# Forward pass of a four-layer hybrid attention and recurrent transformer

A Trainium2 kernel in raw Bass, and a series of changes to it. Each change is traced through the code, then its result is given.

Weights stream through the four-slot `ring`. PE consumes them through `linear`, or through `linear3`, which multiplies high and low halves prepared by a `Cut`. Working tensors are word ranges of the single SBUF tensor `big`, and their lifetimes are separated by `k.fence()` and by the fenced loops of `k.loop`. Each engine counts its finished `do` calls on a `done` semaphore; a mark is a value of that count, and `wait` skips a mark when the engine has already waited for that value or a later one. In the hybrid layers the recurrence runs as two `scan_group` generators, each with four PSUM banks and its own fourteen matrices in `mats`, and their steps are interleaved as the instructions are issued.

## The inputs

The reference program's inputs, by name, type and shape:

~~~text
x: float32 [1, 512, 1024]
p: float32 [2, 1, 512, 256]
positions: int32 [1, 512]
norm_mix_pre: float32 [2, 1024]
w_in: float32 [2, 1024, 6944]
att_sinks: float32 [2, 16]
w_o_att: float32 [2, 1024, 1024]
rw_mu: float32 [2, 3360]
rw_w0: float32 [2, 1024]
rw_w2: float32 [2, 64, 1024]
rw_a0: float32 [2, 1024]
rw_a2: float32 [2, 64, 1024]
rw_g2: float32 [2, 160, 1024]
rw_k_k: float32 [2, 1024]
rw_k_a: float32 [2, 1024]
rw_r_k: float32 [2, 16, 64]
rw_gn_w: float32 [2, 1024]
rw_gn_b: float32 [2, 1024]
w_o_rw: float32 [2, 1024, 1024]
w_out: float32 [2, 1024, 1024]
norm_mix_post: float32 [2, 1024]
norm_ffn_pre: float32 [2, 1024]
w_up: float32 [2, 1024, 5632]
conv_w: float32 [2, 3, 5632]
conv_b: float32 [2, 5632]
w_down: float32 [2, 2816, 1024]
norm_ffn_post: float32 [2, 1024]
w_ple: float32 [2, 256, 1024]
w_ple_gate: float32 [2, 1024, 1024]
norm_ple: float32 [2, 1024]
c_2: float32 [1, 1024]
ctx_2: float32 [1, 256, 1024]
c_ctx_2: float32 [1024]
ada_w_2: float32 [2, 1024, 6144]
ada_b_2: float32 [2, 6144]
norm1_g_2: float32 [2, 1024]
norm2_g_2: float32 [2, 1024]
ffn_w_gu_2: float32 [2, 1024, 5632]
ffn_w_down_2: float32 [2, 2816, 1024]
diff_w_in_2: float32 [1, 1024, 3072]
diff_w_out_2: float32 [1, 1024, 1024]
diff_q_norm_2: float32 [1, 64]
diff_k_norm_2: float32 [1, 64]
diff_lambda_q1_2: float32 [1, 64]
diff_lambda_k1_2: float32 [1, 64]
diff_lambda_q2_2: float32 [1, 64]
diff_lambda_k2_2: float32 [1, 64]
diff_subln_2: float32 [1, 128]
gqa_w_in_2: float32 [1, 1024, 1536]
gqa_w_out_2: float32 [1, 1024, 1024]
gqa_q_norm_2: float32 [1, 128]
gqa_k_norm_2: float32 [1, 128]
gla_w_in_2: float32 [0, 1024, 3072]
gla_gate_w1_fwd_2: float32 [0, 1024, 16]
gla_gate_w2_fwd_2: float32 [0, 16, 512]
gla_gate_b_fwd_2: float32 [0, 512]
gla_gate_w1_bwd_2: float32 [0, 1024, 16]
gla_gate_w2_bwd_2: float32 [0, 16, 512]
gla_gate_b_bwd_2: float32 [0, 512]
gla_out_norm_2: float32 [0, 256]
gla_w_out_2: float32 [0, 1024, 1024]
~~~

## The kernel

This version passes the check below. Parts that the changes do not touch are left out, as marked.

~~~python
from contextlib import ExitStack
import numpy as np
import concourse.bass as bass
import concourse.mybir as mybir
F32 = mybir.dt.float32
F32R = mybir.dt.float32r
I32 = mybir.dt.int32
ALU = mybir.AluOpType
ACT = mybir.ActivationFunctionType
AX_X = mybir.AxisListType.X
ET = mybir.EngineType
P = 128
D = 1024
DT = D // P
S = 512
CTX = 256
T2 = S + CTX
L = 2
PLE = 256
FFN = 2816
FT = FFN // P
NQH, NKVH, HD = 16, 4, 64
CH = 64
NCH = S // CH
EPS = 1e-6
GN_EPS = 64e-5
NEG = -1e30
LAM_INIT = 0.8 - 0.6 * float(np.exp(-0.3 * 0))
DECAY_C = float(np.exp(-0.5))
PIECE = 8
SLOTS = 4
N_HYB = 64 + 16 + 16 + 128 + 24 + 192 + 8 + 16 + 128 + 64 + 16 * FT + 8 * FT + 80
TURN = PIECE * SLOTS
PAD_HYB = -N_HYB % TURN
N_DIFF = 384 + 64 + 64 + 64 + 64 + 16 * FT + 8 * FT
N_GQA = 384 + 64 + 16 + 16 + 64 + 16 * FT + 8 * FT
N_TILES = L * (N_HYB + PAD_HYB) + N_DIFF + N_GQA
# ... lines 38 to 53 left out
CONST = {}
# ... lines 55 to 61 left out
NCONST = _at
class Loop:
    def __init__(self, name, n, var):
        self.name, self.n, self.var, self.open = name, n, var, True
class Counter:
    def __init__(self, k, name):
        self.k, self.name = k, name
        self.sem = k.nc.alloc_semaphore(name)
        self.const = 0
        k.counters.append(self)
    def now(self):
        return (self, self.const, tuple((lp, self.k.per.get((lp.name, self.name), 0)) for lp in self.k.loops))
class Engine:
    def __init__(self, k, eng, name, chain=True):
        self.k, self.eng, self.name, self.chain = k, eng, name, chain
        self.done = Counter(k, f"{name}_done")
        self.tick = k.nc.alloc_semaphore(f"{name}_tick")
        self.seen = {}
    def wait(self, *marks):
        regs, consts = [], []
        for m in marks:
            if m is None:
                continue
            if isinstance(m, list):
                for x in m:
                    self.wait(x)
                continue
            c, const, coefs = m
            open_ = []
            for lp, per in coefs:
                if lp.open:
                    if per:
                        open_.append((lp, per))
                else:
                    const += per * (lp.n - 1)
            if const <= 0 and not open_:
                continue
            key = (c.name, tuple(lp.name for lp, _ in open_))
            if self.seen.get(key, -1) >= const:
                continue
            self.seen[key] = const
            (regs if open_ else consts).append((c, const, open_))
        for c, const, open_ in regs:
            v = const
            for lp, per in open_:
                v = lp.var * per + v
            self.eng.wait_ge(c.sem, v)
            self.eng.sem_inc(self.tick, 1)
        for c, const, _ in consts:
            self.eng.wait_ge(c.sem, const)
    def do(self, fn, *args, w=(), **kw):
        if self.chain:
            self.wait(self.done.now())
        self.wait(*w) if isinstance(w, (list, tuple)) and not (len(w) == 3 and isinstance(w[0], Counter)) else self.wait(w)
        self.done.const += 1
        fn(*args, **kw).then_inc(self.done.sem, 1)
        return self.done.now()
    def dma(self, counter, dst, src, w=()):
        self.wait(*w) if isinstance(w, (list, tuple)) and not (len(w) == 3 and isinstance(w[0], Counter)) else self.wait(w)
        self.eng.dma_start(dst, src).then_inc(counter.sem, 16)
        counter.const += 16
        return counter.now()
class Kit:
# ... lines 125 to 133 left out
    def fence(self):
        marks = [e.done.now() for e in self.engines]
        for e in self.engines:
            e.wait(*[m for m in marks if m[0] is not e.done or e.chain])
    def note(self, name, mark):
        self.counted[("note", name)] = (mark[0].name, mark[1] - self.start[mark[0].name])
# ... lines 140 to 149 left out
    def loop(self, name, n, body, fenced=True):
        start = {c.name: c.const for c in self.counters}
        self.start = start
        with self.nc.Fori(0, n, engines=(ET.PE, ET.Activation, ET.DVE, ET.Pool)) as i:
            lp = Loop(name, n, i)
            self.loops.append(lp)
            for e in self.engines:
                e.seen = {}
            if fenced:
                self.fence()
            body(i)
        self.loops.pop()
        lp.open = False
        for c in self.counters:
            one = c.const - start.get(c.name, 0)
            self.counted[(name, c.name)] = one
            c.const = start.get(c.name, 0) + one * n
        for e in self.engines:
            e.seen = {}
        self.fence()
def program(nc, a, per, probe=None):
    k = Kit(nc, per)
    pe, act, dve, pool = k.pe, k.act, k.dve, k.pool
    V, A, G, T = nc.vector, nc.scalar, nc.gpsimd, nc.tensor
    ring = nc.alloc_sbuf_tensor("ring", [P, TURN, P], F32)
    big = nc.alloc_sbuf_tensor("big", [P, 44160], F32)
    con = nc.alloc_sbuf_tensor("con", [P, NCONST], F32)
    tab = nc.alloc_sbuf_tensor("tab", [P, 2, S], F32)
    par = nc.alloc_sbuf_tensor("par", [P, max(NC1, NC2)], F32)
    sml = nc.alloc_sbuf_tensor("sml", [P, 640], F32)
    ps = nc.alloc_psum_tensor("ps", [P, 8, 512], F32)
    x_spill = nc.dram_tensor("x_spill", [P, DT, S], F32)
    m_spill = nc.dram_tensor("m_spill", [P, DT, S], F32)
    h_spill = nc.dram_tensor("h_spill", [P, DT, S], F32)
    def region(at, *shape):
        n = int(np.prod(shape))
        assert at + n <= 44160, (at, shape)
        v = big[:, at:at + n]
        if len(shape) == 2:
            return v.rearrange("p (a b) -> p a b", b=shape[1])
        if len(shape) == 3:
            return v.rearrange("p (a b c) -> p a b c", b=shape[1], c=shape[2])
        return v
    rounded = {}
    def region_r(at, n, width):
        assert at + n * width <= 44160
        out = []
        for o in range(at, at + n * width, width):
            if (o, width) not in rounded:
                rounded[o, width] = nc.alloc_sbuf_tensor_at(f"rounded{o}_{width}", [P, width], F32R,
                                                            offset=nc.lookup_mloc(big).addr + 4 * o)
            out.append(rounded[o, width][:])
        return out
    X = region(0, DT, T2)
    def c_(name, w=None):
        return con[:, CONST[name]:CONST[name] + (w or 128)]
    def p1(name, j=0, w=1):
        return par[:, COLS1[name] + j:COLS1[name] + j + w]
    def p2(name, j=0, w=1):
        return par[:, COLS2[name] + j:COLS2[name] + j + w]
    full = [Counter(k, f"w_full{s}") for s in range(SLOTS)]
    freed = Counter(k, "w_freed")
    sp_tick = nc.alloc_semaphore("sp_tick")
    n_pieces = N_TILES // PIECE
    for s in range(SLOTS):
        nc.sync.dma_start(ring[:, s * PIECE:(s + 1) * PIECE, :], a["w"][s]).then_inc(full[s].sem, 16)
    with nc.sync.Fori(1, n_pieces // SLOTS) as turn:
        for s in range(SLOTS):
# ... lines 218 to 222 left out
    class Stream:
        pos = 0
    def w_tiles(n=1):
        at = Stream.pos % TURN
        first = at % PIECE == 0
        assert at // PIECE == (at + n - 1) // PIECE
        if first:
            full[at // PIECE].const += 16
            pe.wait(full[at // PIECE].now())
        Stream.pos += n
        return ring[:, at:at + n, :].rearrange("p a b -> p (a b)"), first
    def mm(out, lhsT, rhs, start, stop, first=False, w=()):
        pe.wait(*w)
        i = T.matmul(out, lhsT, rhs, start=start, stop=stop, skip_group_check=True)
        if first:
            i.then_inc(freed.sem, 1)
            freed.const += 1
    def mm_last(out, lhsT, rhs, start, stop, w=()):
        return pe.do(T.matmul, out, lhsT, rhs, start=start, stop=stop, skip_group_check=True, w=w)
    class Banks:
        def __init__(self, ids):
            self.ids, self.i = ids, 0
            self.read = {b: [] for b in ids}
        def take(self):
            b = self.ids[self.i % len(self.ids)]
            self.i += 1
            return b
    def spend(pos_pad):
        for _ in range(pos_pad):
            w, first = w_tiles()
            if first:
                mm(ps[:, 7, 0:2], w, c_("ident")[:, 0:2], True, True, first=True)
    def linear(n_out, kt, rhs, segs, evac, banks, ready):
        pe.wait(*ready)
        for n in range(n_out):
            bs = [banks.take() for _ in segs]
            pe.wait(*[banks.read[b] for b in bs])
            for q in range(kt):
                w, first = w_tiles()
                for si, (c0, cw) in enumerate(segs):
                    args = (ps[:, bs[si], 0:cw], w, rhs(q, c0, cw), q == 0, q == kt - 1)
                    if q == kt - 1 and si == len(segs) - 1:
                        assert not (first and si == 0)
                        mark = mm_last(*args)
                    else:
                        mm(*args, first=first and si == 0)
            r = evac(n, bs, mark)
            for b in bs:
                banks.read[b] = r
    class Cut:
        def __init__(self, at):
# ... lines 274 to 277 left out
            self.ahead = None
        def cut(self, piece):
            slot, i = piece % SLOTS, piece % 2
            full[slot].const += 16
# ... lines 282 to 286 left out
            self.ahead = piece + 1
        def tiles(self, n, more):
            at = Stream.pos % PIECE
            piece = Stream.pos // PIECE
            i = piece % 2
            first = at == 0
            if first:
                if self.ahead is None or self.ahead <= piece:
                    self.cut(piece)
                pe.wait(*self.ready[i])
                if more:
                    self.cut(piece + 1)
            assert at + n <= PIECE
            Stream.pos += n
            sl = slice(at * P, (at + n) * P)
            return self.hi[i][:, sl], self.lo[i][:, sl], first, (i if at + n == PIECE else None)
        def used(self, i, mark):
            if i is not None:
                self.free[i] = [mark]
    def linear3(n_out, kt, act_hi, act_lo, segs, evac, banks, cut, ready, more_after):
        for n in range(n_out):
            bs = [banks.take() for _ in segs]
            pe.wait(*[banks.read[b] for b in bs])
            for q in range(kt):
                more = more_after or (Stream.pos // PIECE + 1) * PIECE < cut_end[0]
                hi, lo, first, whole = cut.tiles(1, more)
                if n == 0:
                    pe.wait(ready(q))
                todo = [(si, w, x) for w, xs in ((hi, (act_hi, act_lo)), (lo, (act_hi,)))
                        for si in range(len(segs)) for x in xs]
                left = [sum(t[0] == si for t in todo) for si in range(len(segs))]
                for m_, (si, w, x) in enumerate(todo):
                    c0, cw = segs[si]
                    left[si] -= 1
                    args = (ps[:, bs[si], 0:cw], w, x(q, c0, cw), q == 0 and left[si] == 2,
                            q == kt - 1 and left[si] == 0)
                    if m_ == len(todo) - 1 and (q == kt - 1 or whole is not None):
                        mark = mm_last(*args)
                        cut.used(whole, mark)
                    else:
                        mm(*args, first=first and m_ == 0)
            r = evac(n, bs, mark)
            for b in bs:
                banks.read[b] = r
    cut_end = [0]
    def cut_up_to(tiles):
        cut_end[0] = Stream.pos + tiles
    def halves(n, raw, hi, lo, w=(), lo_engine=None):
        marks = []
        for j in range(n):
            h = act.do(A.copy, hi(j), raw(j), w=w)
            marks.append(dve.do(V.tensor_tensor, lo(j), raw(j), hi(j).bitcast(F32), ALU.subtract, w=[h, *w]))
        return marks
    def sum_sq(src, n, segs, ones, bank_of, sq, ready=()):
        marks = [None, None]
        for j in range(n):
# ... lines 343 to 350 left out
        return marks[(n - 1) % 2]
    def rsqrt(dst, src, eps, w=()):
        t = dve.do(V.tensor_scalar, dst, src, eps, None, ALU.add, w=w)
        t = act.do(A.activation, dst, dst, ACT.Sqrt, w=t)
        return dve.do(V.reciprocal, dst, dst, w=t)
# ... lines 356 to 372 left out
    def dump(name, ap):
        if probe and name in probe:
            k.fence()
            act.dma(dump_d, a["d_" + name], ap)
            act.wait(dump_d.now())
            act.do(A.copy, sml[:, 639:640], sml[:, 638:639])
            k.fence()
# ... lines 380 to 382 left out
    TWO_PI = 6.283185307179586
# ... lines 384 to 387 left out
    MAGIC = 12582912.0
# ... lines 389 to 400 left out
    COS, SIN = tab[:, 0, :], tab[:, 1, :]
    dump("tab", tab[:])
    def norm_to(dst, segs, gain, bank_of, tmp_at, shift=None):
        lo, wd = 0, sum(c for _, c in segs)
        sq = lambda i: region(tmp_at + i * wd, 1, wd)[:, 0, :]
# ... lines 406 to 409 left out
        for j in range(DT):
            for si, (c0, cw) in enumerate(segs):
                dve.do(V.scalar_tensor_tensor, dst[:, j, c0:c0 + cw], X[:, j, c0:c0 + cw], gain(j, si),
                       rs[:, c0:c0 + cw], ALU.mult, ALU.mult)
                if shift is not None:
                    dve.do(V.tensor_scalar, dst[:, j, c0:c0 + cw], dst[:, j, c0:c0 + cw], shift(j, si), None, ALU.add)
    def add_normed(Z, gain, bank, tmp_at, ready=()):
        sq = lambda i: region(tmp_at + i * S, 1, S)[:, 0, :]
        rs = sq(2)
        t = sum_sq(lambda j: Z[:, j, :], DT, SEG1, c_("ones_d"), [bank], sq, ready)
        rsqrt(rs, ps[:, bank, :], EPS, w=t)
        for j in range(DT):
# ... lines 422 to 424 left out
    def ffn_out(A_, Z, segs, banks):
        last = []
        def evac(n, bs, mark):
# ... lines 428 to 430 left out
            last[:] = r
            return r
        linear(DT, FT, lambda q, c0, cw: A_[:, q, c0:c0 + cw], segs, evac, banks, ())
        return last
    A1 = 10240
    H = region(6144, DT, S)
    TMP = A1 + 20480
    def hybrid(layer):
        act.dma(load_p, par[:, 0:NC1], a["par1"][bass.ds(layer, 1)].rearrange("a p c -> p (a c)"))
        for e in k.engines:
            e.wait(load_p.now())
        norm_to(H, SEG1, lambda j, si: p1("pre", j), [7], TMP)
        dump("h", H)
        k.fence()
        act.dma(st_x, x_spill.ap(), X[:, :, 0:S])
        hr = lambda q, c0, cw: H[:, q, c0:c0 + cw]
        Q, O, KK, VT = (region(A1, DT, S), region(A1 + 4096, DT, S), region(A1 + 8192, 2, S),
                        region(A1 + 9216, 4, 256))
        M = region(A1 + 12288, DT, S)
        banks = Banks([0, 1, 2, 3])
        rot_read = {4: [], 5: []}
        raw = [region(TMP + i * S, 1, S)[:, 0, :] for i in range(2)]
        t1 = [region(TMP + (2 + i) * S, 1, S)[:, 0, :] for i in range(2)]
        t2 = [region(TMP + (4 + i) * S, 1, S)[:, 0, :] for i in range(2)]
        done = {"raw": [[], []], "t1": [[], []]}
        def rope_to(dst):
            def evac(n, bs, mark):
                i = n % 2
                r = act.do(A.copy, raw[i], ps[:, bs[0], :], w=[mark, *done["raw"][i]])
                m = mm_last(ps[:, 4 + i, :], c_("rot_nx"), raw[i], True, True, w=[r, *rot_read[4 + i]])
                c = pool.do(G.tensor_tensor, t1[i], raw[i], COS, ALU.mult, w=[r, *done["t1"][i]])
                s = dve.do(V.tensor_tensor, t2[i], ps[:, 4 + i, :], SIN, ALU.mult, w=m)
                rot_read[4 + i] = [s]
                f = dve.do(V.tensor_tensor, dst[:, n, :], t1[i], t2[i], ALU.add, w=c)
                done["t1"][i] = [f]
                done["raw"][i] = [c, m]
                return [r]
            return evac
        linear(DT, DT, hr, SEG1, rope_to(Q), banks, [dve.done.now()])
        linear(2, DT, hr, SEG1, rope_to(KK), banks, ())
        pe.wait(*[banks.read[b] for b in banks.ids])
        for q in range(DT):
            w, first = w_tiles(2)
            for tt in range(4):
                args = (ps[:, tt, 0:256], H[:, q, tt * P:(tt + 1) * P], w, q == 0, q == DT - 1)
                if q == DT - 1:
                    m = mm_last(*args)
                else:
                    mm(*args, first=first and tt == 0)
        t = act.do(A.copy, VT, ps[:, 0:4, 0:256], w=m)
        dump("q", Q)
        k.fence()
        sc_read, pt_read = [], []
        Pb = [region(TMP + 1024 * (1 + i), 4, 256) for i in range(2)]
        PT = [region(TMP + 1024 * (3 + i), 4, 256) for i in range(2)]
        pt_used = [[], []]
        o_read = {6: [], 7: []}
        pb_used = [[], []]
        def scores(n, g):
            k0 = max(n - 1, 0) * P
            kw = (n + 1) * P - k0
            pe.wait(*sc_read)
            for hh in range(4):
                h = 4 * g + hh
                kr = 64 * (g % 2)
                qs = Q[64 * (h % 2):64 * (h % 2) + 64, h // 2, n * P:(n + 1) * P]
                ks = KD[h % 2][64 * (h % 2):64 * (h % 2) + 64, g, k0:k0 + kw]
                o = ps[:, hh % 2, (hh // 2) * 256 + 256 - kw:(hh // 2) * 256 + 256]
                if hh == 3:
                    return mm_last(o, qs, ks, True, True)
                mm(o, qs, ks, True, True)
        KDUP = region(TMP + 5120, 4, S)
        KD = (KDUP, KDUP)
        for g in range(4):
            src = KK[64 * (g % 2):64 * (g % 2) + 64, g // 2, :]
            for half in range(2):
                act.do(A.copy, KDUP[64 * half:64 * half + 64, g, :], src)
        k.fence()
        steps = [(n, g) for n in range(4) for g in range(4)]
        ready = {}
        Sb2 = [region(TMP + 7168 + 1024 * i, 4, 256) for i in range(2)]
        def span(n):
            kw = P if n == 0 else 256
            return kw, 256 - kw
        def softmax(it):
            n, g = steps[it]
            i = it % 2
            kw, lo = span(n)
            Sb = Sb2[i]
            mx, nm, sm, es = (sml[:, 16 * i + 4 * q:16 * i + 4 * q + 4] for q in range(4))
            band = con[:, CONST["band"] + lo:CONST["band"] + 256].unsqueeze(1).to_broadcast([P, 2, kw])
            for half in range(2):
                t = dve.do(V.tensor_tensor, Sb[:, 2 * half:2 * half + 2, lo:256],
                           ps[:, half, :].rearrange("p (h c) -> p h c", c=256)[:, :, lo:256], band, ALU.add,
                           w=[sc_mark[it], *s_used[i]])
            sc_read[:] = [t]
            dve.do(V.tensor_reduce, mx, Sb[:, :, lo:256], AX_X, ALU.max)
            sink = p1("sinks", 4 * g, 4)
            dve.do(V.scalar_tensor_tensor, mx, mx, HD ** -0.5, sink, ALU.mult, ALU.max)
            dve.do(V.tensor_scalar, nm, mx, -1.0, None, ALU.mult)
            t = dve.do(V.tensor_tensor, es, sink, mx, ALU.subtract)
            for hh in range(4):
                act.do(A.activation, Pb[i][:, hh, lo:256], Sb[:, hh, lo:256], ACT.Exp, bias=nm[:, hh:hh + 1],
                       scale=HD ** -0.5, accum_out=sm[:, hh:hh + 1], w=[t, *pb_used[i]])
            t = act.do(A.activation, es, es, ACT.Exp)
            s_used[i] = [t]
            return t
        def weigh(it, t):
            n, g = steps[it]
            i = it % 2
            kw, lo = span(n)
            sm, es = sml[:, 16 * i + 8:16 * i + 12], sml[:, 16 * i + 12:16 * i + 16]
            dve.do(V.tensor_tensor, sm, sm, es, ALU.add, w=t)
            t = dve.do(V.reciprocal, sm, sm)
            return pool.do(G.tensor_tensor, Pb[i][:, :, lo:256], Pb[i][:, :, lo:256],
                           sm.unsqueeze(2).to_broadcast([P, 4, kw]), ALU.mult, w=t)
        def turn(it):
            n, g = steps[it]
            i = it % 2
            kw, lo = span(n)
            pe.wait(ready[it], *pt_read)
            for hh in range(4):
                for b in range(kw // P):
# ... lines 554 to 568 left out
        def weighted_values(it):
            n, g = steps[it]
            i = it % 2
            kw, lo = span(n)
            bank = 6 + i
            pe.wait(*pt_read, *o_read[bank])
            for hh in range(4):
                half = hh % 2
                for b in range(kw // P):
                    vt = VT[:, (n if n == 0 else n - 1) + b, g * 64:(g + 1) * 64]
                    o = ps[64 * half:64 * half + 64, bank, (hh // 2) * P:(hh // 2 + 1) * P]
                    args = (o, vt, PT[i][:, 2 * (hh % 2) + hh // 2, b * P:(b + 1) * P], b == 0, b == kw // P - 1)
                    if hh == 3 and b == kw // P - 1:
                        m = mm_last(*args)
                    else:
                        mm(*args)
            pt_used[i] = [m]
            o_read[bank] = [act.do(A.copy, O[:, 2 * g:2 * g + 2, n * P:(n + 1) * P],
                                   ps[:, bank, 0:256].rearrange("p (a c) -> p a c", c=P), w=m)]
        sc_mark = {0: scores(*steps[0])}
        s_used = [[], []]
        for it in range(len(steps) + 1):
            if it < len(steps):
                t = softmax(it)
                if it + 1 < len(steps):
                    sc_mark[it + 1] = scores(*steps[it + 1])
            if it > 0:
                turn(it - 1)
            if it < len(steps):
                ready[it] = weigh(it, t)
            if it > 0:
                weighted_values(it - 1)
        dump("o", O)
        k.fence()
        gt = [region(TMP + i * S, 1, S)[:, 0, :] for i in range(2)]
        def gated(src, dst, extra=None):
            banks = Banks([0, 1, 2, 3])
            used = [[], []]
            for n in range(DT):
                i = n % 2
                def ev_gate(_, bs, mark):
                    return [act.do(A.activation, gt[i], ps[:, bs[0], :], ACT.Sigmoid, w=[mark, *used[i]])]
                def ev_y(_, bs, mark):
                    r = dve.do(V.tensor_tensor, dst[:, n, :] if extra is None else gt[i], ps[:, bs[0], :], gt[i],
                               ALU.mult, w=[mark, act.done.now()])
                    used[i] = [r]
                    if extra is not None:
                        used[i] = [dve.do(V.tensor_tensor, dst[:, n, :], gt[i], extra[:, n, :], ALU.add)]
                    return [r]
                linear(1, DT, hr, SEG1, ev_gate, banks, ())
                linear(1, DT, lambda q, c0, cw: src[:, q, c0:c0 + cw], SEG1, ev_y, banks, ())
        gated(O, M)
        dump("m", M)
        k.fence()
        act.dma(st_m, m_spill.ap(), M)
        LOW = region(A1 + 32256, 3, S)
        RKV = region(A1, 3 * DT, S)
        zb = [region(TMP + i * 520, 1, 520)[:, 0, :] for i in range(2)]
        dd = [region(TMP + 1040 + i * S, 1, S)[:, 0, :] for i in range(2)]
        for i in range(2):
            t = dve.do(V.memset, zb[i][:, 0:1], 0.0)
        act.wait(t)
        def shifted(dst, mu):
            used = [[], []]
            def evac(n, bs, mark):
                i = n % 2
                r = act.do(A.copy, zb[i][:, 1:S + 1], ps[:, bs[0], :], w=[mark, *used[i]])
                d = pool.do(G.tensor_tensor, dd[i], zb[i][:, 0:S], zb[i][:, 1:S + 1], ALU.subtract, w=[r, *used[i]])
                u = dve.do(V.scalar_tensor_tensor, dst(n), dd[i], mu(n), zb[i][:, 1:S + 1],
                           ALU.mult, ALU.add, w=d)
                used[i] = [u]
                return [r]
            return evac
        banks = Banks([0, 1, 2, 3])
        linear(3, DT, hr, SEG1, shifted(lambda n: LOW[:, n, :], lambda n: p1("mu_low", n)), banks, ())
        spend_to_turn()
        for e in k.engines:
            e.wait(st_m.now(), st_x.now())
        def rkv(i):
            b = Banks([0, 1, 2, 3])
            linear(DT, DT, hr, SEG1,
                   shifted(lambda n: RKV[:, bass.ds(i * DT + n, 1), :].rearrange("p a c -> p (a c)"),
                           lambda n: par[:, bass.ds(i * DT + (COLS1["mu_rkv"] + n), 1)]), b, ())
        k.loop("rkv", 3, rkv)
        dump("rkv", RKV)
        act.do(A.activation, LOW[0:64, 0, :], LOW[0:64, 0, :], ACT.Tanh)
        t = act.do(A.activation, LOW[:, 1:3, :], LOW[:, 1:3, :], ACT.Sigmoid)
        pe.wait(t)
        R, K, Vv = region(A1, DT, S), region(A1 + 4096, DT, S), region(A1 + 8192, DT, S)
        AT, BB = region(A1 + 12288, DT, S), region(A1 + 16384, DT, S)
        BON = X
        f = [region(TMP + i * S, 1, S)[:, 0, :] for i in range(20)]
        PC = sml[:, 32:32 + DT * NCH].rearrange("p (c j) -> p c j", j=DT)
        ka1 = sml[:, 24:32]
        t = dve.do(V.tensor_scalar, ka1, p1("k_a", 0, 8), -1.0, 1.0, ALU.mult, ALU.add)
        act.wait(t)
        prev = [[], []]
        for j in range(DT):
# ... lines 667 to 670 left out
            pe.wait(*pw)
            w, first = w_tiles()
            mm(ps[:, bw, :], w[0:64, :], LOW[0:64, 0, :], True, True, first=first)
            m = mm_last(ps[:, ba, :], w[64:128, :], LOW[64:128, 0, :], True, True)
            t = act.do(A.activation, sg, ps[:, bw, :], ACT.Sigmoid, bias=p1("w0", j), w=[m, *pw])
            ti = act.do(A.activation, ia, ps[:, ba, :], ACT.Sigmoid, bias=p1("a0", j), w=m)
            dve.do(V.tensor_scalar, sg, sg, -DECAY_C, None, ALU.mult, w=t)
            tl = dve.do(V.tensor_tensor_scan, Lc, con[:, CONST["segs"]:CONST["segs"] + S], sg, 0.0, ALU.mult, ALU.add)
# ... lines 679 to 681 left out
            te = act.do(A.activation, eM, eM, ACT.Exp, w=td)
            tk = dve.do(V.tensor_scalar, kk0, K[:, j, :], p1("k_k", j), None, ALU.mult)
            tq = act.do(A.activation, sq, kk0, ACT.Square, w=tk)
            m = mm_last(ps[:, bs_, :], c_("blk"), sq, True, True, w=tq)
# ... lines 686 to 710 left out
        GP = DT // 2
        NB = 14
# ... lines 713 to 715 left out
        NAMES = ("AR", "cA", "cR", "B", "K", "V", "X", "Y", "Pw", "OT", "ARB", "AAK", "ARK", "ST")
        mats = [{n: region(rooms[NB * g + x], GP, P) for x, n in enumerate(NAMES)} for g in range(2)]
        k.fence()
        def block(m, u):
            return m[64 * u:64 * u + 64, :, 64 * u:64 * u + 64]
        def scan_group(g, turn, n_chunks):
# ... lines 722 to 728 left out
            def product(*terms, w=()):
                b = 4 * g + n_taken[0] % 4
                n_taken[0] += 1
                pe.wait(*read[b], *w)
                for j in range(GP):
                    for n, (lt, rh) in enumerate(terms):
                        args = (ps[:, b, j * P:(j + 1) * P], lt[:, j, :], rh[:, j, :], n == 0, n == len(terms) - 1)
                        if j == GP - 1 and n == len(terms) - 1:
                            m = mm_last(*args)
                        else:
                            mm(*args)
                return b, m
            def transposed(src, w=()):
                b = 4 * g + n_taken[0] % 4
                n_taken[0] += 1
# ... lines 744 to 751 left out
            def out_of(b):
                return ps[:, b, :].rearrange("p (j c) -> p j c", c=P)
            def keep_act(dst, bm, w=()):
                b, m = bm
                read[b] = [act.do(A.copy, dst, out_of(b), w=[m, *w])]
                return read[b][0]
            def keep_dve(dst, bm, plus=None, w=()):
                b, m = bm
                if plus is None:
                    read[b] = [dve.do(V.tensor_copy, dst, out_of(b), w=[m, *w])]
                else:
                    read[b] = [dve.do(V.tensor_tensor, dst, out_of(b), plus, ALU.add, w=[m, *w])]
                return read[b][0]
            def masked(dst, bm, part, mask):
                b, m = bm
                for u in range(2):
                    rows = slice(64 * u, 64 * u + 64)
                    src = ps[rows, b, :].rearrange("p (j x c) -> p j x c", x=2, c=CH)[:, :, part, :]
                    mk = con[rows, CONST[mask]:CONST[mask] + CH].unsqueeze(1).to_broadcast([64, GP, CH])
                    t = dve.do(V.tensor_tensor, block(dst, u), src, mk, ALU.mult, w=m)
                read[b] = [t]
                return t
            end = None
            for sub in range(n_chunks):
                cols = bass.ds(turn * (n_chunks * CH) + sub * CH, CH)
                AR4 = AR.rearrange("p j (x c) -> p j x c", c=CH)
                t_ar = pool.do(G.tensor_copy, AR4[:, :, 0, :], AT[:, mine, cols], w=end)
                t_ar2 = act.do(A.copy, AR4[:, :, 1, :], R[:, mine, cols], w=end)
                def blocks_in(e, f, dst, src):
                    for u in range(2):
                        t = e.do(f, block(dst, u), src[64 * u:64 * u + 64, mine, cols], w=end)
                    return t
                t_b = blocks_in(dve, V.tensor_copy, MB, BB)
# ... lines 785 to 789 left out
                ba = product((MB, AR), w=[t_ar, t_ar2, t_b])
                ka = product((MK, AR), w=[t_k])
                t_y = masked(MY, ba, 0, "m_diagT")
                yield
                tb = transposed(MB)
                tx = transposed(MY, w=[t_y])
                masked(OT, ba, 0, "m_offT")
                t_arb = masked(ARB, ba, 1, "m_incT")
                t_x = keep_act(MX, tx)
                t_p = pool.do(G.tensor_tensor, PW, MX, ident_b, ALU.add, w=t_x)
                masked(AAK, ka, 0, "m_strT")
                t_ark = masked(ARK, ka, 1, "m_incT")
                yield
                x2 = product((MY, MX), w=[t_x])
                y2 = product((MX, MY))
                t_x = keep_act(MX, x2, w=[y2[1], t_p])
                t_y = keep_dve(MY, y2)
                t_tb = keep_act(MB, tb)
                yield
                y4 = product((MX, MY), w=[t_x, t_y])
                x4 = product((MY, MX))
                p2 = product((MY, PW), w=[t_p])
                t_y = keep_dve(MY, y4, w=[p2[1]])
                t_x = keep_act(MX, x4)
                t_p = keep_dve(PW, p2, PW, w=[t_p])
                tk = transposed(MK)
                t_tk = keep_act(MK, tk)
                yield
                y8 = product((MX, MY), w=[t_x, t_y])
                p3 = product((MY, PW), w=[t_p])
                t_y = keep_act(MY, y8, w=[p3[1]])
# ... lines 821 to 825 left out
                t_p = keep_dve(PW, p4, PW)
                rr = product((cA, ST), (AAK, MV), w=[t_a, t_ark, t_tv])
                t_rr = keep_act(AR, rr)
                yield
# ... lines 830 to 846 left out
                yield
                st = product((MB, MX), (MK, MV), w=[t_u, t_tb, t_tk])
                yy = product((ST, cR), (MX, ARB), (MV, ARK), w=[t_r, t_arb, t_ark])
                t_st = keep_dve(ST, st, ST, w=[yy[1]])
                pc = sml[:, bass.ds(turn * (n_chunks * DT) + (sub * DT + 32 + GP * g), GP)]
                t_st = dve.do(V.tensor_tensor, ST, ST, pc.unsqueeze(2).to_broadcast([P, GP, P]), ALU.mult)
                for u in range(2):
                    rows = slice(64 * u, 64 * u + 64)
                    t = act.do(A.copy, R[rows, mine, cols],
                               ps[rows, yy[0], :].rearrange("p (j c) -> p j c", c=P)[:, :, 64 * u:64 * u + 64],
                               w=yy[1])
                read[yy[0]] = [t]
                pe.wait(t_st)
                end = yy[1]
                yield
        PER_TURN = 2
        def scan_turn(i):
            groups = [scan_group(g, i, PER_TURN) for g in range(2)]
            for _ in zip(*groups):
                pass
        k.loop("chunks", NCH // PER_TURN, scan_turn)
        dump("y", R)
        act.dma(ld_h, H, h_spill.ap())
        Y = R
        prev = [[], []]
        for j in range(DT):
            o = 5 * (j % 2)
            sq, var, gg, c5, _ = f[o:o + 5]
            b0 = 3 * (j % 2)
            pe.wait(*prev[j % 2])
            m = mm_last(ps[:, b0, :], c_("blk_64"), Y[:, j, :], True, True)
            t = dve.do(V.tensor_tensor, Y[:, j, :], Y[:, j, :], ps[:, b0, :], ALU.subtract, w=m)
            t = act.do(A.activation, sq, Y[:, j, :], ACT.Square, w=[t, *prev[j % 2]])
            m = mm_last(ps[:, b0 + 1, :], c_("blk_64"), sq, True, True, w=t)
            w, first = w_tiles()
            w2_, first2 = w_tiles()
            mm(ps[:, b0 + 2, :], w, LOW[:, 1, :], True, False, first=first)
            mg = mm_last(ps[:, b0 + 2, :], w2_[0:32, :], LOW[0:32, 2, :], False, True)
            rsqrt(var, ps[:, b0 + 1, :], GN_EPS, w=m)
            dve.do(V.tensor_tensor, Y[:, j, :], Y[:, j, :], var, ALU.mult)
            dve.do(V.tensor_scalar, Y[:, j, :], Y[:, j, :], p1("gn_w", j), p1("gn_b", j), ALU.mult, ALU.add)
            dve.do(V.tensor_tensor, Y[:, j, :], Y[:, j, :], BON[:, j, 0:S], ALU.add)
            t = dve.do(V.tensor_tensor, Y[:, j, :], Y[:, j, :], ps[:, b0 + 2, :], ALU.mult, w=mg)
            prev[j % 2] = [t, act.done.now()]
        dump("yg", Y)
        k.fence()
        MA = region(A1 + 4096, DT, S)
        act.dma(ld_m, MA, m_spill.ap())
        act.dma(ld_x, X[:, :, 0:S], x_spill.ap())
        dve.wait(ld_m.now())
        pe.wait(ld_h.now())
        MIX, Z = region(A1 + 12288, DT, S), region(A1 + 8192, DT, S)
        gated(Y, MIX, MA)
        k.fence()
        banks = Banks([0, 1, 2, 3])
        m_hi, m_lo = region_r(A1, DT, S), region_r(A1 + 12288, DT, S)
        lo_marks = halves(DT, lambda j: MIX[:, j, :], lambda j: m_hi[j], lambda j: m_lo[j])
        def ev_z(n, bs, mark):
            return [act.do(A.copy, Z[:, n, :], ps[:, bs[0], :], w=mark)]
        cut_up_to(64)
        linear3(DT, DT, lambda q, c0, cw: m_hi[q][:, c0:c0 + cw], lambda q, c0, cw: m_lo[q][:, c0:c0 + cw], SEG1,
                ev_z, banks, Cut(A1 + 29824), lambda q: lo_marks[q], False)
        pool.wait(ld_x.now())
        dve.wait(ld_x.now())
        add_normed(Z, lambda j: p1("post", j), 7, TMP)
        k.fence()
        dump("x1", X[:, :, 0:S])
        norm_to(H, SEG1, lambda j, si: p1("fpre", j), [7], TMP)
        k.fence()
        AC = region(A1, FT, S)
        ZF = region(A1 + FT * S, DT, S)
        TF = A1 + (FT + DT) * S
        ub = [region(TF + i * 520, 1, 520)[:, 0, :] for i in range(4)]
        cv = [region(TF + 2080 + i * S, 1, S)[:, 0, :] for i in range(4)]
        h_hi, h_lo = region_r(A1 + 19488, DT, S), region_r(6144, DT, S)
        for u in ub:
            dve.do(V.memset, u[:, 0:2], 0.0)
        spend_to_turn()
        halves(DT, lambda j: H[:, j, :], lambda j: h_hi[j], lambda j: h_lo[j])
        cut = Cut(A1 + 29824)
        cut.cut(Stream.pos // PIECE)
        k.fence()
        def ffn_pair(i):
# ... lines 930 to 944 left out
                    def col(base, step=0):
                        return par[:, bass.ds(at + (COLS1[base] + step), 1)]
# ... lines 947 to 969 left out
        def ev_zf(n, bs, mark):
            return [act.do(A.copy, ZF[:, n, :], ps[:, bs[0], :], w=mark)]
# ... lines 972 to 979 left out
        PT_ = region(A1, 2, S)
        E = region(A1 + 1024, DT, S)
# ... lines 982 to 994 left out
            def ev_e(_, bs, mark):
                kept["b"], kept["m"] = bs[0], mark
                return []
# ... lines 998 to 1012 left out
    def spend_to_turn():
        spend(-Stream.pos % TURN)
    def hybrid_loop(i):
        hybrid(i)
# ... lines 1017 to 1067 left out
    def mod_norm(which, segs):
        norm_to(H2, segs, lambda j, si: gs[:, 16 * which + 2 * j + si:16 * which + 2 * j + si + 1],
                [6, 7], TB2, shift=lambda j, si: mods[:, 24 * which + j, si:si + 1])
        k.fence()
# ... lines 1072 to 1075 left out
    def cut_h2(wd):
        return halves(DT, lambda j: H2[:, j, 0:wd], lambda j: h2_hi[j][:, 0:wd], lambda j: h2_lo[j][:, 0:wd])
# ... lines 1078 to 1100 left out
    rope_ends = [[], []]
    def head_norm_rope(dst, n_tiles, gain, ones, rot, segs_of):
        raws = [region(TB2 + i * T2, 1, T2)[:, 0, :] for i in range(2)]
        sqs = [region(TB2 + (2 + i) * T2, 1, T2)[:, 0, :] for i in range(2)]
# ... lines 1105 to 1156 left out
    def swiglu(segs):
# ... lines 1158 to 1161 left out
        AC = region(A2, FT, T2)
# ... lines 1163 to 1187 left out
    def attention_steps(steps, parts, scale, combine, values, out):
        n_parts = len(parts(steps[0]))
        E = [[region(TB2 + (2 * i + q) * T2, 1, T2)[:, 0, :] for q in range(2)] for i in range(2)]
# ... lines 1191 to 1195 left out
        def tail_transposes(s_):
            i = s_ % 2
            nb = state[s_] // P
            pe.wait(*ready[s_], *t_read)
            for b in range(nb):
                o = ps[:, 4 + b // 4, (b % 4) * P:(b % 4 + 1) * P]
# ... lines 1202 to 1265 left out
    VTM = region(A2 + 2 * 6144, 6, D)
# ... lines 1267 to 1336 left out
    def gqa_parts(step):
        h, qt = step
        return [(Q2[:, h, qt * P:(qt + 1) * P], (lambda c0, cw: K2[:, h // 4, c0:c0 + cw]), 0)]
    def gqa_combine(E, st_, n):
        return dve.do(V.tensor_scalar, E[0], E[0], st_[0][:, 2:3], None, ALU.mult)
# ... lines 1342 to 1357 left out
def _tiles(w):
    kk, nn = w.shape
    return w.reshape(kk // P, P, nn // P, P).transpose(2, 0, 1, 3).reshape(-1, P, P)
def _rows(w, width):
    kk, nn = w.shape
    return (w.reshape(kk // P, P, nn // (width * P), width, P).transpose(2, 0, 3, 1, 4).reshape(-1, P, P))
def _inter(*ws):
    cols = [w.reshape(w.shape[0] // P, P, w.shape[1] // P, P).transpose(2, 0, 1, 3) for w in ws]
    return np.concatenate(cols, axis=1).reshape(-1, P, P)
def _feat(v):
    return v.reshape(-1, P).T
def _zeros(*shape):
    return np.zeros(shape, np.float32)
def _constants():
    con = np.zeros((P, NCONST), np.float32)
    def put(name, m):
        con[:, CONST[name]:CONST[name] + m.shape[1]] = m
# ... lines 1375 to 1409 left out
    put("invf", np.tile(inv, 4)[:, None])
    return con
def _axial(dh):
# ... lines 1413 to 1419 left out
    return np.stack([np.tile(np.cos(ang).T, (n, 1)), np.tile(np.sin(ang).T, (n, 1))], axis=1).astype(np.float32)
def layout(i):
# ... lines 1422 to 1461 left out
    def put1(l, name, m):
        par1[l, :, COLS1[name]:COLS1[name] + m.shape[1]] = m
    def put2(name, m):
        par2[:, COLS2[name]:COLS2[name] + m.shape[1]] = m
# ... lines 1466 to 1480 left out
    put2("dq", np.tile(f["diff_q_norm_2"][0], 2)[:, None])
    put2("dk", np.tile(f["diff_k_norm_2"][0], 2)[:, None])
# ... lines 1483 to 1490 left out
    def fm(x):
        return np.ascontiguousarray(x.T.reshape(-1, P, x.shape[0]).transpose(1, 0, 2))
# ... lines 1493 to 1499 left out
def _build(arrays, per, new_bass, probe=None):
    nc = new_bass()
    aps = {n: nc.dram_tensor("in_" + n, v.shape, mybir.dt.from_np(v.dtype), kind="ExternalInput").ap()
           for n, v in arrays.items()}
    aps["out"] = nc.dram_tensor("out_x", (P, DT, S), F32, kind="ExternalOutput").ap()
    for n, s in (probe or {}).items():
        aps["d_" + n] = nc.dram_tensor("dump_" + n, s, F32, kind="ExternalOutput").ap()
# ... lines 1507 to 1511 left out
    def new_bass():
        return bacc.Bacc("TRN2", target_bir_lowering=False, num_devices=1)
# ... lines 1514 to 1521 left out
~~~

## The check

Each version is built for the chip and then run in the instruction-level simulator with its race detector on. The run must end, and the outputs must be finite and agree with the reference within bounds. A version can fail by a data race (a PSUM bank conflict among them), a semaphore race, a deadlock, NaN or inf, wrong values, a read of memory that it has not written, or a refusal by the build. The simulator fills memory that was never written with NaN and refuses most reads of bytes that still belong to an earlier tile.

## Change 1, to the kernel above

~~~diff
--- before.py
+++ after.py
@@ -443,7 +443,11 @@
         dump("h", H)
         k.fence()
         act.dma(st_x, x_spill.ap(), X[:, :, 0:S])
-        hr = lambda q, c0, cw: H[:, q, c0:c0 + cw]
+        h_hi, h_lo = region_r(A1 + 16384, DT, S), region_r(TMP + 7680, DT, S)
+        hm = halves(DT, lambda j: H[:, j, :], lambda j: h_hi[j], lambda j: h_lo[j])
+        hh = lambda q, c0, cw: h_hi[q][:, c0:c0 + cw]
+        hl = lambda q, c0, cw: h_lo[q][:, c0:c0 + cw]
+        none = lambda q: None
         Q, O, KK, VT = (region(A1, DT, S), region(A1 + 4096, DT, S), region(A1 + 8192, 2, S),
                         region(A1 + 9216, 4, 256))
         M = region(A1 + 12288, DT, S)
@@ -466,17 +470,20 @@
                 done["raw"][i] = [c, m]
                 return [r]
             return evac
-        linear(DT, DT, hr, SEG1, rope_to(Q), banks, [dve.done.now()])
-        linear(2, DT, hr, SEG1, rope_to(KK), banks, ())
+        cut = Cut(A1 + 12288)
+        cut_up_to(96)
+        linear3(DT, DT, hh, hl, SEG1, rope_to(Q), banks, cut, lambda q: hm[q], False)
+        linear3(2, DT, hh, hl, SEG1, rope_to(KK), banks, cut, none, False)
         pe.wait(*[banks.read[b] for b in banks.ids])
         for q in range(DT):
-            w, first = w_tiles(2)
+            hi, lo, first, whole = cut.tiles(2, (Stream.pos // PIECE + 1) * PIECE < cut_end[0])
             for tt in range(4):
-                args = (ps[:, tt, 0:256], H[:, q, tt * P:(tt + 1) * P], w, q == 0, q == DT - 1)
-                if q == DT - 1:
-                    m = mm_last(*args)
-                else:
-                    mm(*args, first=first and tt == 0)
+                toks = slice(tt * P, (tt + 1) * P)
+                o = ps[:, tt, 0:256]
+                mm(o, h_hi[q][:, toks], hi, q == 0, False, first=first and tt == 0)
+                mm(o, h_hi[q][:, toks], lo, False, False)
+                m = mm_last(o, h_lo[q][:, toks], hi, False, q == DT - 1)
+            cut.used(whole, m)
         t = act.do(A.copy, VT, ps[:, 0:4, 0:256], w=m)
         dump("q", Q)
         k.fence()
@@ -508,7 +515,7 @@
         k.fence()
         steps = [(n, g) for n in range(4) for g in range(4)]
         ready = {}
-        Sb2 = [region(TMP + 7168 + 1024 * i, 4, 256) for i in range(2)]
+        Sb2 = [region(A1 + 12288 + 1024 * i, 4, 256) for i in range(2)]
         def span(n):
             kw = P if n == 0 else 256
             return kw, 256 - kw
@@ -601,8 +608,10 @@
         dump("o", O)
         k.fence()
         gt = [region(TMP + i * S, 1, S)[:, 0, :] for i in range(2)]
-        def gated(src, dst, extra=None):
+        def gated(h_hi, h_lo, s_hi, s_lo, ready, dst, extra=None):
             banks = Banks([0, 1, 2, 3])
+            cut = Cut(TMP + 1024)
+            cut_up_to(128)
             used = [[], []]
             for n in range(DT):
                 i = n % 2
@@ -615,9 +624,13 @@
                     if extra is not None:
                         used[i] = [dve.do(V.tensor_tensor, dst[:, n, :], gt[i], extra[:, n, :], ALU.add)]
                     return [r]
-                linear(1, DT, hr, SEG1, ev_gate, banks, ())
-                linear(1, DT, lambda q, c0, cw: src[:, q, c0:c0 + cw], SEG1, ev_y, banks, ())
-        gated(O, M)
+                linear3(1, DT, lambda q, c0, cw: h_hi[q][:, c0:c0 + cw], lambda q, c0, cw: h_lo[q][:, c0:c0 + cw],
+                        SEG1, ev_gate, banks, cut, none, False)
+                linear3(1, DT, lambda q, c0, cw: s_hi[q][:, c0:c0 + cw], lambda q, c0, cw: s_lo[q][:, c0:c0 + cw],
+                        SEG1, ev_y, banks, cut, lambda q: ready[q], False)
+        o_hi, o_lo = region_r(A1, DT, S), region_r(A1 + 8192, DT, S)
+        om = halves(DT, lambda j: O[:, j, :], lambda j: o_hi[j], lambda j: o_lo[j])
+        gated(h_hi, h_lo, o_hi, o_lo, om, M)
         dump("m", M)
         k.fence()
         act.dma(st_m, m_spill.ap(), M)
@@ -640,15 +653,20 @@
                 return [r]
             return evac
         banks = Banks([0, 1, 2, 3])
-        linear(3, DT, hr, SEG1, shifted(lambda n: LOW[:, n, :], lambda n: p1("mu_low", n)), banks, ())
+        cut = Cut(TMP + 2080)
+        cut_up_to(24)
+        linear3(3, DT, hh, hl, SEG1, shifted(lambda n: LOW[:, n, :], lambda n: p1("mu_low", n)), banks, cut,
+                none, False)
         spend_to_turn()
         for e in k.engines:
             e.wait(st_m.now(), st_x.now())
         def rkv(i):
             b = Banks([0, 1, 2, 3])
-            linear(DT, DT, hr, SEG1,
+            cut = Cut(TMP + 2080)
+            cut_up_to(64)
+            linear3(DT, DT, hh, hl, SEG1,
                    shifted(lambda n: RKV[:, bass.ds(i * DT + n, 1), :].rearrange("p a c -> p (a c)"),
-                           lambda n: par[:, bass.ds(i * DT + (COLS1["mu_rkv"] + n), 1)]), b, ())
+                           lambda n: par[:, bass.ds(i * DT + (COLS1["mu_rkv"] + n), 1)]), b, cut, none, False)
         k.loop("rkv", 3, rkv)
         dump("rkv", RKV)
         act.do(A.activation, LOW[0:64, 0, :], LOW[0:64, 0, :], ACT.Tanh)
@@ -859,11 +877,13 @@
                 pe.wait(t_st)
                 end = yy[1]
                 yield
-        PER_TURN = 2
+        PER_TURN, LAG = 2, 3
         def scan_turn(i):
-            groups = [scan_group(g, i, PER_TURN) for g in range(2)]
-            for _ in zip(*groups):
-                pass
+            first, second = (scan_group(g, i, PER_TURN) for g in range(2))
+            for _ in range(LAG):
+                next(first)
+            for _ in second:
+                next(first, None)
         k.loop("chunks", NCH // PER_TURN, scan_turn)
         dump("y", R)
         act.dma(ld_h, H, h_spill.ap())
@@ -893,10 +913,15 @@
         MA = region(A1 + 4096, DT, S)
         act.dma(ld_m, MA, m_spill.ap())
         act.dma(ld_x, X[:, :, 0:S], x_spill.ap())
-        dve.wait(ld_m.now())
-        pe.wait(ld_h.now())
+        for e in (act, dve):
+            e.wait(ld_m.now(), ld_h.now())
         MIX, Z = region(A1 + 12288, DT, S), region(A1 + 8192, DT, S)
-        gated(Y, MIX, MA)
+        h_hi, h_lo = region_r(A1 + 8192, DT, S), region_r(6144, DT, S)
+        y_hi, y_lo = region_r(A1 + 16384, DT, S), region_r(A1, DT, S)
+        hm = halves(DT, lambda j: H[:, j, :], lambda j: h_hi[j], lambda j: h_lo[j])
+        pe.wait(hm[-1])
+        ym = halves(DT, lambda j: Y[:, j, :], lambda j: y_hi[j], lambda j: y_lo[j])
+        gated(h_hi, h_lo, y_hi, y_lo, ym, MIX, MA)
         k.fence()
         banks = Banks([0, 1, 2, 3])
         m_hi, m_lo = region_r(A1, DT, S), region_r(A1 + 12288, DT, S)
~~~

The change feeds the hybrid layer's projections to `linear3` as high and low halves, moves `Sb2`, and starts the second `scan_group` `LAG` steps after the first. Two things are to be checked: whether `h_hi`, `h_lo` and each `Cut` buffer occupy bytes that nothing else needs while they are live, and whether both generators in `scan_turn` issue all their instructions in an order whose waits can be met.

`h_hi` fills words 26624–30720 of `big` and `h_lo` 38400–42496. Until `rkv` ends, their neighbours stop short: `M` ends at 26624, `KDUP` at 37888, `RKV` at 22528, and `LOW` begins at 42496. `Sb2` now takes 22528–24576. `o_hi` and `o_lo` cover the dead `Q`, `KK` and `VT`. A `Cut` serves two pieces in two halves, 4 × 1,024 words: 22528–26624, then 31744–35840 behind `gt`, then 32800–36896 behind `dd`. A fence separates successive users. The second `gated` lays `h_lo`, `y_lo`, `MA`, `h_hi`, `MIX`, `y_hi`, `gt` and its `Cut` end to end from 6144 to 35840; each in-place subtract waits for its copy `h`. No live range is shared.

Let a generator yield N times. `first` gets 3 calls, then one `next(first, None)` after each of `second`'s N yields: 3 + N calls, where N + 1 exhaust it. `second` is exhausted by the `for`. Every wait printed in `scan_group` takes a mark returned by an instruction already issued, so no circle can form. Banks 0–3 and 4–7 stay separate.

Verdict: it passes the check.

Result: the version passed the check.

## Change 2, on top of change 1

~~~diff
--- before.py
+++ after.py
@@ -877,13 +877,11 @@
                 pe.wait(t_st)
                 end = yy[1]
                 yield
-        PER_TURN, LAG = 2, 3
+        PER_TURN = 2
         def scan_turn(i):
-            first, second = (scan_group(g, i, PER_TURN) for g in range(2))
-            for _ in range(LAG):
-                next(first)
-            for _ in second:
-                next(first, None)
+            groups = [scan_group(g, i, PER_TURN) for g in range(2)]
+            for _ in zip(*groups):
+                pass
         k.loop("chunks", NCH // PER_TURN, scan_turn)
         dump("y", R)
         act.dma(ld_h, H, h_spill.ap())
~~~

The change removes `LAG` from `scan_turn` and steps the two `scan_group` generators together through `zip`. Two things are to be checked: whether `zip` carries both generators past their last instruction in every turn, and whether the banks, the buffers in `mats` and the marks of each group are ordered correctly without any offset between the groups.

`zip(*groups)` calls `next` on group 0 and then on group 1. Both run the same body with `n_chunks` equal to 2, so each yields the same number of times, N. On round N + 1 group 0 ends and `zip` stops, leaving group 1 suspended at its Nth `yield`. That `yield` follows `end = yy[1]` as the last statement of the `sub` loop, and `scan_group` ends there. Both groups have issued everything.

`b = 4 * g + n_taken[0] % 4` keeps group 0 on banks 0–3 and group 1 on banks 4–7. `rooms[NB * g + x]` with 14 names gives entries 0–13 and 14–27. Inside a group, `x2` takes `ba`'s bank, and `pe.wait(*read[b])` holds it for the `ARB` mask, which was issued one step earlier in the same generator.

A mark counts its engine's `do` calls in issue order, so calls of the other group in between only raise later counts. Every wait printed in `scan_group` names an instruction already issued, and `k.loop` fences each turn. No offset enters any of these waits.

Verdict: it passes the check.

Result: the version passed the check.

## Change 3, on top of change 1

~~~diff
--- before.py
+++ after.py
@@ -515,7 +515,7 @@
         k.fence()
         steps = [(n, g) for n in range(4) for g in range(4)]
         ready = {}
-        Sb2 = [region(A1 + 12288 + 1024 * i, 4, 256) for i in range(2)]
+        Sb2 = [region(TMP + 7168 + 1024 * i, 4, 256) for i in range(2)]
         def span(n):
             kw = P if n == 0 else 256
             return kw, 256 - kw
~~~

The change places the two score buffers `Sb2` at `TMP + 7168` instead of `A1 + 12288`. Two things are to be checked: whether `Sb2` begins past the last byte of `KDUP`, which `scores` reads while `softmax` writes, and whether `h_lo`, placed at `TMP + 7680`, keeps the values that `halves` wrote until the last `linear3` that reads it.

`KDUP = region(TMP + 5120, 4, S)` holds 4 × 512 = 2,048 words and ends at `TMP + 7168`. `Sb2[0]` starts exactly there, so the score writes of `softmax` leave the keys that `scores` reads intact. The first place holds.

`Sb2` has two buffers of 1,024 words, `TMP + 7168` to `TMP + 9216`. `h_lo` starts at `TMP + 7680` with eight windows of 512, so `h_lo[0]` is the upper half of `Sb2[0]` and `h_lo[1]` and `h_lo[2]` are all of `Sb2[1]`. `halves` fills these windows before the projections. In attention, the `tensor_tensor` that adds `band` writes `Sb[:, ..., lo:256]`; from `n = 1` on `lo` is 0, so every word of both buffers is replaced.

The windows are still needed. `gated(h_hi, h_lo, ...)` runs next, and at `q == 0` its first `linear3` multiplies `hi` by `h_lo[0]`, whose bytes were last written through `big`. The simulator refuses that read. On a chip the gate would multiply masked scores in place of these low halves, so the values would be wrong there too.

Verdict: it reads memory that it has not written, or goes out of bounds.

Result: the version read memory that it had not written, or went out of bounds.

~~~text
RuntimeError: Attempt to read data for sbuf tensor rounded38400_512_479 (id: 20) accessed memory that's potentially conflicting with
  - big (line 175, 
~~~
